# A change to a kernel

A Trainium2 kernel in raw Bass. Each change is traced through the code before it is run; then its result is given, and at the end why.

## The inputs

From the reference program:

~~~python
D_MODEL = 1024
BATCH = 1
SEQ = 256
DEPTH = 2
MEM_LEN = 256
CONV_CH = D_MODEL // 4
CONV_WIDTH = 31
CONV_PAD = (CONV_WIDTH - 1) // 2
DIFF_HEADS = 4
DIFF_W = D_MODEL // 2
DIFF_DV = DIFF_W // DIFF_HEADS
DIFF_DH = DIFF_DV // 2
DIFF_QK_W = DIFF_HEADS * 2 * DIFF_DH
MEM_HEADS = 4
MEM_W = D_MODEL // 4
MEM_DH = MEM_W // MEM_HEADS
MIX_W = CONV_CH + DIFF_W + MEM_W
IN_W = 2 * CONV_CH + 2 * DIFF_QK_W + DIFF_W + MEM_W
D_FF = 4 * D_MODEL
N_BUCKETS = 32
MAX_DISTANCE = 128
Q_BLOCK = 128
ALPHA = (2.0 * DEPTH) ** 0.25
BETA = (8.0 * DEPTH) ** -0.25
LN_EPS = 1e-5
DEPTH_2 = 1
CHUNK = 64
EPS = 1e-6
ATTN_HEADS = 16
HEAD_DIM = 64
Q_RANK = 256
KV_RANK = 128
IDX_HEADS = 16
IDX_DIM = 64
TOPK_MAX = 256
NUM_BUCKETS = 32
D_INNER = 2 * D_MODEL
SSD_HEADDIM = 64
SSD_HEADS = D_INNER // SSD_HEADDIM
SSD_GROUPS = 8
D_STATE = 128
CONV_W = 4
CONV_DIM = D_INNER + 2 * SSD_GROUPS * D_STATE
D_FF_2 = -(-8 * D_MODEL // (3 * 256)) * 256
IN_COLS = int(sum(IN_SIZES))
def setup_inputs(seed=0):
    out = dict(first_inputs(seed))
    for name, value in second_inputs(seed + 1).items():
        if name != "x":
            out[name + "_2"] = value
    return out
def setup_inputs(seed=0):
    import zlib
    import numpy as np
    out = dict(_drawn_inputs(seed))
    spreads = {}
    factors = {'conv_b': 7.12,
     'conv_ln_g': 8.0,
     'conv_ln_b': 8.0,
     'lambda_q1': 3.715,
     'lambda_k1': 3.048,
     'lambda_q2': 4.105,
     'lambda_k2': 4.213,
     'diff_norm_g': 8.0,
     'post_norm_mix_2': 3.797,
     'pre_norm_ffn_2': 2.833,
     'post_norm_ffn_2': 4.113,
     'q_norm_2': 5.859,
     'kv_norm_2': 8.0,
     'rel_bias_2': 4.253,
     'kidx_norm_2': 6.589,
     'conv_b_2': 8.0,
     'd_skip_2': 3.568,
     'ssd_norm_2': 4.002}
    for name, (base, spread) in spreads.items():
        noise = np.random.default_rng([zlib.crc32(name.encode()), seed]).standard_normal(out[name].shape)
        drawn = base * np.exp(spread * noise) if base else spread * noise
        out[name] = __import__('jax').numpy.asarray(drawn.astype(out[name].dtype))
    for name, factor in factors.items():
        out[name] = (out[name] * factor).astype(out[name].dtype)
    return out
~~~

## The kernel

This version passes the check below. Parts that the changes do not touch are left out, as marked.

~~~python
from contextlib import ExitStack
import numpy as np
import concourse.bass as bass
from concourse import mybir
ALU = mybir.AluOpType
ACT = mybir.ActivationFunctionType
F32 = mybir.dt.float32
I32 = mybir.dt.int32
X = mybir.AxisListType.X
P = 128
T = 256
TT = T // P
D = 1024
DC = D // P
DEPTH = 2
FF = 4 * D
FC = FF // P
# ... lines 18 to 22 left out
RING = 3
ACCS = 4
UCOLS = 512
UROWS = 8
LAYER_UNITS = 30
# ... lines 28 to 30 left out
H, Q = T // 2, UCOLS // 2
UP_UNITS, DOWN_UNITS = FF // UCOLS, 2 * (FF // (UROWS * P))
FFN_UNITS = UP_UNITS + DOWN_UNITS
GROUPS = UP_UNITS + 2
# ... lines 35 to 66 left out
SSD_HEADS = 32
# ... lines 68 to 74 left out
KEPT = 384
# ... lines 76 to 91 left out
BLOCK_UNITS = block_units()
EARLY_BIAS = 3
BIAS_END = (2, 4, 6, 12, 14, 16, 18, 20)
def tail_units():
    names = [parts[0][0] for parts in BLOCK_UNITS]
    first_z = names.index("w_o_ssd_2") - INNER // UCOLS
    tail, group = [], 0
    for n in range(first_z, len(BLOCK_UNITS)):
        name, k0, kn = BLOCK_UNITS[n][0][:3]
        depth = {"w_o_ssd_2": 2 * DC, "w_ffn_out_2": FC2}.get(name, DC)
        tail.append((n, group, kn // 2, k0 == 0, k0 + kn == depth))
        group += k0 + kn == depth
# ... lines 104 to 111 stand in the diff
def arrived(n):
    before = 16 * DEPTH * LAYER_UNITS // RING
    return before + 16 * sum(len(BLOCK_UNITS[m]) for m in range(n % RING, n + 1, RING))
class Steps:
    def __init__(self, engine, semaphore):
        self.engine, self.semaphore, self.n = engine, semaphore, 0
# ... lines 118 to 125 left out
def build(nc, a, out, stop=None):
    with ExitStack() as ctx:
        def sb(name, shape, dt=F32):
            return ctx.enter_context(nc.sbuf_tensor(name, shape, dt))
        def sem(name):
            return ctx.enter_context(nc.semaphore(name))
        ring = sb("ring", [P, RING, UROWS, UCOLS])
        ident = sb("ident", [P, P])
# ... lines 134 to 142 left out
        ysq = sb("ysq", [P, DC, T])
        st = sb("st", [P, 2, T])
        stw = sb("stw", [P, 2, T])
        hid = sb("hid", [P, FC, T])
# ... lines 147 to 150 left out
        mid = sb("mid", [P, 24, T])
# ... lines 152 to 162 left out
        tri = sb("tri", [P, KEPT])
# ... lines 164 to 187 left out
        dtv = sb("dtv", [P, TT, SSD_HEADS])
        dte = sb("dte", [P, TT, SSD_HEADS])
        dtp = sb("dtp", [P, TT, SSD_HEADS])
        da = sb("da", [P, TT, SSD_HEADS])
        acum = sb("acum", [P, TT, SSD_HEADS])
# ... lines 193 to 204 left out
        sgb, gtmp, ya, yb = mid[:, 0:8, :], mid[:, 8:12, :], mid[:, 16:24, :], mid[:, 8:16, :]
# ... lines 206 to 231 left out
        acc = [ctx.enter_context(nc.psum_tensor(f"acc{i}", [P, 2, T], F32)) for i in range(ACCS)]
        scr = [ctx.enter_context(nc.psum_tensor(f"scr{i}", [P, 2, T], F32)) for i in range(2)]
        ptb = ctx.enter_context(nc.psum_tensor("ptb", [P, 4, P], F32))
        pvw = ctx.enter_context(nc.psum_tensor("pvw", [P, 4, P], F32))
        pvb = pvw[:, 0:2, :]
        pv_z = pvw[:, :, :].rearrange("p (h a) b -> p h (a b)", h=2)
        def flat12(t):
            return t.rearrange("p a b -> p (a b)").rearrange("p (i k n) -> p i k n", i=3, k=4)
# ... lines 240 to 251 left out
        quads = big[:, 24:32, :].rearrange("p (s a) t -> p s (a t)", s=8)
        tail_t = [flat12(t) for t in (big[:, 0:12, :], big[:, 12:24, :])]
        ffn_t = [flat12(t) for t in (mid[:, 0:12, :], mid[:, 12:24, :])]
        sz = [b.rearrange("p a t -> p (a t)").rearrange("p (k t) -> p k t", t=H) for b in (
            pt[:, 0, :, :], kiz[:, :, :], ysq[:, 6:8, :], pt[:, 1, :, :])]
        sys_ = [halves3(b, 4) for b in (ysq[:, 0:6, :], y[:, 0:6, :])]
        mix2 = hid[:, 0:8, :]
        smix = hid[:, 8:16, :].rearrange("p a b -> p (a b)").rearrange("p (i k t) -> p i k t", i=4, k=4)
        shid2 = [halves3(b, kn) for b, kn in ((hid[:, 0:6, :], 4), (hid[:, 6:12, :], 4), (hid[:, 24:29, :], 3))]
        ydown = y[:, :, :].rearrange("p a b -> p (a b)").rearrange("p (t h d) -> p t h d", t=TT, h=2)
        ygain = x[:, :, :].rearrange("p a b -> p (a b)").rearrange("p (t h d) -> p t h d", t=TT, h=2)
# ... lines 263 to 268 stand in the diff
        ymix = ysq[:, :, :].rearrange("p a b -> p (a b)").rearrange("p (t h d) -> p t h d", t=TT, h=2)
        xn = hid[:, 24:32, :].rearrange("p a b -> p (a b)").rearrange("p (t h d) -> p t h d", t=TT, h=2)
        squared_x = work[:, 0:2, :].rearrange("p a b -> p (a b)")
        ssq_mix, ssum_mix, rmix = dte[:, 0, 0:8].rearrange("p (t i) -> p t i", t=TT), dte[:, 1, 0:TT], dte[:, 1, TT:2 * TT]
        ssq_x, ssum_x, rx = da[:, 0, 0:4].rearrange("p (t i) -> p t i", t=TT), da[:, 1, 0:TT], da[:, 1, TT:2 * TT]
        early_banks = [b[:, :, :].rearrange("p a b -> p (a b)") for b in (scr[0], scr[1], ptb, pvw)]
        turn_banks = [acc[0], acc[1], scr[0], ptb[:, :, :].rearrange("p (i a) b -> p i (a b)", i=2)]
        squared = ysq[:, 0, :]
        ssq, ssum, rdown = dtv[:, 0, 0:8].rearrange("p (t i) -> p t i", t=TT), dtv[:, 1, 0:TT], dtv[:, 1, TT:2 * TT]
# ... lines 278 to 286 left out
        loaded = [sem(f"loaded{i}") for i in range(RING)]
        used = sem("used")
        filled = sem("filled")
        drained = sem("drained")
# ... lines 291 to 315 left out
        t_ready, t_free, sx_ready, sh_ready = map(sem, ("t_ready", "t_free", "sx_ready", "sh_ready"))
        ma_full, mb_full, mc_full, mz_full = map(sem, ("ma_full", "mb_full", "mc_full", "mz_full"))
        ma_free, mb_free, mc_free, mz_free = map(sem, ("ma_free", "mb_free", "mc_free", "mz_free"))
        c_step, relu_done = sem("c_step"), sem("relu_done")
# ... lines 320 to 325 left out
        i_full, relu_ready, relu_used = map(sem, ("i_full", "relu_ready", "relu_used"))
        pre_used, silu_done = sem("pre_used"), sem("silu_done")
        dt_sum, dt_exp, dt_log, da_ready = map(sem, ("dt_sum", "dt_exp", "dt_log", "da_ready"))
        cb_full, cb_free, ab_full, d_ready, dexp_ready, m_ready = map(sem, (
            "cb_full", "cb_free", "ab_full", "d_ready", "dexp_ready", "m_ready"))
# ... lines 331 to 337 stand in the diff
            "mixsq_ready", "mixsum_ready", "rmix_ready", "xsqt_ready", "xsum_ready", "rx_ready"))
        units = layer_units()
        block = ctx.enter_context(nc.Block())
        def rows_of(name, dram):
            return dram.rearrange("(r p) -> r p", p=P)
        SMALL_DMAS = len(LAYER_ROWS) + len(SHARED_ROWS) + 4
        @block.sync
        def _(sp):
            sp.sem_inc(used, RING)
            def layer_unit(l, n):
                name, k0, kn, c0, cn = units[n]
                s = n % RING
# ... lines 350 to 352 left out
                sp.dma_start(ring[:, s, 0:kn, 0:cn], src.rearrange("o (k p) n -> p (o k) n", p=P)).then_inc(loaded[s], 16)
            sp.dma_start(ident[:, :], a["k_ident"]).then_inc(ident_in, 16)
            sp.dma_start(mtok, a["mem"][0].rearrange("(t p) d -> p t d", p=P)).then_inc(mem_in, 16)
            sp.wait_ge(used, 1)
            for i, arrived_half in enumerate((mem_half_in, loaded[0])):
                src = a["w_mem_kv"][0, i * 4 * P:(i + 1) * 4 * P, :]
                sp.dma_start(ring[:, 0, 4 * i:4 * i + 4, :], src.rearrange("(k p) n -> p k n", p=P)).then_inc(arrived_half, 16)
# ... lines 360 to 378 left out
            for n, parts in enumerate(BLOCK_UNITS):
                s = n % RING
                sp.wait_ge(used, DEPTH * LAYER_UNITS + n + 1)
                flat = ring[:, s].rearrange("p k n -> p (k n)")
                for name, k0, kn, c0, cn, at_col in parts:
                    if name == "w_uv_2":
                        sp.dma_start(flat[:, 0:1024].rearrange("p (h d) -> p h d", d=64),
                                     a[name].rearrange("h c d -> c h d")).then_inc(loaded[s], 16)
# ... lines 387 to 389 left out
                    sp.dma_start(dst, src).then_inc(loaded[s], 16)
# ... lines 391 to 396 left out
        def _(pool):
            pool.wait_ge(loaded[0], 16)
# ... lines 399 to 405 left out
            for g in range(4):
                pool.dma_start(posk[32 * g:32 * g + 32, :], positions[:, 64 * g:64 * g + 64].broadcast_to([32, 64])).then_inc(pos_in, 16)
            pool.dma_start(posq, positions.broadcast_to([P, T])).then_inc(pos_in, 16)
# ... lines 409 to 413 left out
            for h in range(4):
                pool.dma_start(strips[h * P * 2 * T:(h + 1) * P * 2 * T].rearrange("(p j) -> p j", p=P),
                               strip_rows[h:h + 1, :].broadcast_to([P, 2 * T])).then_inc(bias_out, 16)
# ... lines 417 to 422 left out
            for l in range(DEPTH):
# ... lines 424 to 438 left out
                for q in range(4):
                    a11, a12 = hid[:, 8 * q:8 * q + 4, 0:H], hid[:, 8 * q + 4:8 * q + 8, 0:H]
                    a21, a22 = hid[:, 8 * q:8 * q + 4, H:T], hid[:, 8 * q + 4:8 * q + 8, H:T]
                    s1, s2, s4 = sh[:, q % 2, 0], sh[:, q % 2, 1], sh[:, q % 2, 2]
                    base = 16 * l + 4 * q
# ... lines 444 to 446 left out
                    pool.tensor_tensor(s1, a21, a22, ALU.add).then_inc(sh_ready, 1)
                    pool.wait_ge(sh_ready, base + 1)
                    pool.tensor_tensor(a21, a11, a21, ALU.subtract).then_inc(sh_ready, 1)
                    pool.tensor_tensor(s2, s1, a11, ALU.subtract).then_inc(sh_ready, 1)
                    pool.wait_ge(sh_ready, base + 3)
                    pool.tensor_tensor(s4, a12, s2, ALU.subtract).then_inc(sh_ready, 1)
            def token_sums2(base, a11, a12, a21, a22, s1, s2, s3, s4):
                pool.tensor_tensor(s1, a21, a22, ALU.add).then_inc(sh_ready, 1)
                pool.wait_ge(sh_ready, base + 1)
                pool.tensor_tensor(s3, a11, a21, ALU.subtract).then_inc(sh_ready, 1)
                pool.tensor_tensor(s2, s1, a11, ALU.subtract).then_inc(sh_ready, 1)
                pool.wait_ge(sh_ready, base + 3)
# ... lines 459 to 471 left out
        def _(act):
# ... lines 473 to 486 left out
            def full():
                act.wait_ge(filled, bank[0] + 1)
                bank[0] += 1
                return acc[(bank[0] - 1) % ACCS]
# ... lines 491 to 552 left out
            for l in range(DEPTH):
                bank[0] = 0
                def full():
                    act.wait_ge(filled, l * LAYER_ACCS + HEAD_ACCS + bank[0] + 1)
                    bank[0] += 1
                    return acc[(bank[0] - 1) % ACCS]
# ... lines 559 to 630 left out
                for t in range(TT):
# ... lines 632 to 638 left out
                    for c in range(4):
                        act.activation(x[:, c, t * P:(t + 1) * P], back_low[:, c * P:(c + 1) * P], ACT.Identity,
                                       scale=pc[:, 32 + c:33 + c], bias=pc[:, 40 + c:41 + c]).then_inc(xlow_ready, 1)
# ... lines 642 to 652 left out
                def ada_scale(j):
                    n = ADA_AT[j]
                    act.wait_ge(loaded[n % RING], 16 * (LAYER_UNITS // RING * l + n // RING + 1))
                    for k in range(DC):
                        act.activation(ring[:, n % RING, k, :], ring[:, n % RING, k, :], ACT.Copy, scale=silc[:, 1, k:k + 1]).then_inc(ada_scaled, 1)
# ... lines 658 to 670 left out
                act.activation(mod[:, l:l + 1, :].rearrange("p o c -> p (o c)"),
                               ptb[:, 0, 0:24], ACT.Copy).then_inc(ada_back, 1)
                first_bank(UP_UNITS + 1)
                for t in range(TT):
                    act.wait_ge(mean2_ready, TT * l + t + 1)
                    steps.link(act.activation(rs0[:, t:t + 1], mv[:, t, 1:2], ACT.Ln, bias=LN_EPS))
                    act.activation(rs0[:, t:t + 1], rs0[:, t:t + 1], ACT.Exp, scale=-0.5).then_inc(tok2_rstd, 1)
# ... lines 678 to 680 left out
                for t in range(TT):
                    act.wait_ge(back2_low_full, TT * l + t + 1)
                    for c in range(4):
                        act.activation(x[:, c, t * P:(t + 1) * P], back2[t][0][:, c * P:(c + 1) * P], ACT.Identity,
                                       scale=pc[:, 48 + c:49 + c], bias=pc[:, 56 + c:57 + c]).then_inc(x2low_ready, 1)
# ... lines 686 to 689 left out
            def copied(dst, src, func=ACT.Copy, **more):
                act.activation(dst, src, func, **more).then_inc(drained, 1)
            def own_drain():
                act.wait_ge(drained, DONE + bank[0])
            def inverse_rms2(n, scale=1.0, eps=RMS_EPS):
                act.wait_ge(ms_full, n)
                act.activation(stw[:, 0, :], ms, ACT.Ln, scale=scale, bias=eps).then_inc(ms_ln, 1)
                act.wait_ge(ms_ln, n)
                act.activation(stw[:, 1, :], stw[:, 0, :], ACT.Exp, scale=-0.5).then_inc(rstd_ready, 1)
# ... lines 699 to 712 left out
            for j in range(4):
                act.activation(ysq[:, 2 * j:2 * j + 2, :], x[:, 2 * j:2 * j + 2, :], ACT.Square).then_inc(xsq_ready, 1)
# ... lines 715 to 729 left out
            for i in range(2):
# ... lines 731 to 734 left out
                act.activation(latr[i], latr[i], ACT.Exp, scale=-0.5).then_inc(lat_rstd, 1)
            for ci in range(EARLY_BIAS, 8):
                bias_back(ci)
                if ci == EARLY_BIAS:
                    act.wait_ge(turn_full, 4)
                    for n in range(4):
                        act.activation(xtok_h[:, n // 2, n % 2, :], early_banks[n], ACT.Copy).then_inc(xn_low, 1)
# ... lines 742 to 746 left out
            def index_relu(p):
                act.wait_ge(i_full, p + 1)
                for m in range(2):
# ... lines 750 to 752 left out
                    act.activation(relu2[:, n % 4], scr[m][:, :, :], ACT.Relu).then_inc(relu_ready, 1)
# ... lines 754 to 758 left out
            def output_back2(i):
                act.wait_ge(o_full, DEPTH * STEPS + i + 1)
                t, j = i // 8, i % 8
                act.activation(q2[:, 2 * j:2 * j + 2, t * P:(t + 1) * P], pvb[:, :, :], ACT.Copy).then_inc(o_drained, 1)
# ... lines 763 to 769 left out
            for b2 in range(16):
                if b2 >= FIRST2:
                    slot2(2 * (b2 - FIRST2))
                    slot2(2 * (b2 - FIRST2) + 1)
                b = full()
# ... lines 775 to 797 stand in the diff
            def decays(g):
                for u in range(2):
                    act.wait_ge(d_ready, 2 * g + u + 1)
                    act.activation(dec[:, 2 * u:2 * u + 2, :], dec[:, 2 * u:2 * u + 2, :], ACT.Exp).then_inc(dexp_ready, 1)
            decays(0)
            for g in range(SSD_GROUPS):
                b = full()
                if g < 4:
                    copied(sgb[:, 2 * g:2 * g + 2, :], b[:, :, :], ACT.Tanh, scale=0.5)
# ... lines 807 to 814 left out
            def first_bank2(k):
                act.wait_ge(ma_full, TAIL_G + k + 1)
                act.wait_ge(mz_free, TAIL_G + k + 1)
                act.activation(quads[:, 6:8, :], acc[2 * ((k + 1) % 2)][:, :, :], ACT.Copy).then_inc(ma_free, 1)
            def combined(k):
                act.wait_ge(mz_free, TAIL_G + k + 2)
# ... lines 821 to 827 left out
            def square_z(k):
                act.wait_ge(zy_ready, k + 1)
                act.activation(hid[:, 4 * k:4 * k + 4, :], ys[:, 4 * k:4 * k + 4, :], ACT.Square).then_inc(zsq_ready, 1)
            def row_out(n):
                act.wait_ge(row_full, n + 1)
                act.activation(gain_rows[n // 2][:, n % 2, :], back_high, ACT.Copy, scale=float(D)).then_inc(row_back, 1)
# ... lines 834 to 841 left out
            def row_rstd(total, total_ready, out_ap, out_sem):
                act.wait_ge(total_ready, 1)
                steps.link(act.activation(out_ap, total, ACT.Ln, scale=1.0 / D, bias=RMS_EPS))
                act.activation(out_ap, out_ap, ACT.Exp, scale=-0.5).then_inc(out_sem, 1)
# ... lines 846 to 872 left out
            for h in range(2):
                act.activation(xn[:, 0, h, :], otok_h[:, 0, h, :], ACT.Copy, scale=rx[:, 0:1]).then_inc(xn_low, 1)
# ... lines 875 to 880 left out
            for j in range(FC2 // 2):
# ... lines 882 to 885 left out
                act.activation(ztmp[:, j % 2], quads[:, 0:5:4, :], ACT.Silu).then_inc(gate_done, 1)
# ... lines 887 to 893 left out
        def _(dve):
# ... lines 895 to 897 left out
            dve.sem_inc(mb_free, 2)
            dve.sem_inc(mc_free, 2)
            dve.sem_inc(mz_free, 1)
# ... lines 901 to 905 left out
            for m in range(2):
                dve.wait_ge(mem_full, m + 1)
                j = 2 * m + 1
                dve.tensor_copy(memT[:, 2 * j:2 * j + 2, :], scr[m][:, :, :]).then_inc(mem_copied, 1)
# ... lines 910 to 986 left out
            def weight_sums(u):
                n = FFN_AT[u]
                w, t, base = ring[:, n % RING], tsum[u % 2], 4 * (FFN_UNITS * l + u)
                b11, b12, b21, b22 = w[:, 0:4, 0:Q], w[:, 0:4, Q:], w[:, 4:8, 0:Q], w[:, 4:8, Q:]
# ... lines 991 to 999 left out
            def token_sums():
                dve.wait_ge(xlow_ready, DC * (l + 1))
                dve.wait_ge(xhigh_ready, DC * (l + 1))
                a11, a12, a21, a22 = x[:, 0:4, 0:H], x[:, 4:8, 0:H], x[:, 0:4, H:T], x[:, 4:8, H:T]
# ... lines 1004 to 1011 left out
            def combine(g, top_done=None):
                s = 1 - g % 2
                before = GROUPS * l + g
# ... lines 1015 to 1066 left out
            for l in range(DEPTH):
# ... lines 1068 to 1129 left out
                for u in range(FFN_UNITS):
# ... lines 1131 to 1138 left out
                    elif u >= FFN_UNITS - 2:
# ... lines 1140 to 1148 left out
                        dve.wait_ge(mz_free, GROUPS * l + UP_UNITS + h + 2)
# ... lines 1150 to 1161 left out
            def bank_out(n):
                dve.wait_ge(drained, DONE + n)
# ... lines 1164 to 1244 left out
            for b2 in range(16):
# ... lines 1246 to 1249 left out
                if b2 >= FIRST2:
                    for i in range(2):
                        k = 2 * (b2 - FIRST2) + i
                        if k < STEPS2:
                            logits2(k)
# ... lines 1255 to 1271 stand in the diff
                for u in range(2):
                    dve.wait_ge(ab_full, 2 * g + u + 1)
                    for m in range(2):
                        h = 4 * g + 2 * u + m
                        ts(dec[:, 2 * u + m, 0:T], scr[u][:, m, :], acum[:, 0, h:h + 1], 0.0, ALU.subtract, ALU.min)
                        ins = ts(dec[:, 2 * u + m, T:KEPT], scr[u][:, m, P:T], acum[:, 1, h:h + 1], 0.0, ALU.subtract, ALU.min)
# ... lines 1278 to 1288 left out
                    ins.then_inc(m_ready, 1)
            differences(0)
            matrices(0)
            for g in range(SSD_GROUPS):
                if g + 1 < SSD_GROUPS:
# ... lines 1294 to 1305 stand in the diff
                    if i == 0:
                        steps.mark(ins)
                ins.then_inc(ys_ready, 1)
            steps.sync()
            dve.wait_ge(ys_ready, SSD_GROUPS)
            def unit_sums(m, t):
                n, k, kn, first, last = TAIL[m]
                w, base = ring[:, n % RING], TAIL_T + 4 * m
                b11, b12, b21, b22 = w[:, 0:kn, 0:Q], w[:, 0:kn, Q:], w[:, kn:2 * kn, 0:Q], w[:, kn:2 * kn, Q:]
                dve.wait_ge(loaded[n % RING], arrived(n))
                if m >= 2 and not TAIL[m - 2][4]:
                    dve.wait_ge(t_free, DEPTH * (DOWN_UNITS - 2) + long_units_before(m - 1))
                tt(t[:, 0, 0:kn], b12, b11, ALU.subtract).then_inc(t_ready, 1)
                tt(b12, b22, b12, ALU.subtract).then_inc(t_ready, 1)
                dve.wait_ge(t_ready, base + 1)
# ... lines 1321 to 1345 stand in the diff
                combine2(k, in_quad(0), in_quad(1), in_quad(4), in_quad(5))
            def combine2_tokens(k, h, which):
                s, before = (k + 1) % 2, TAIL_G + k
                flat = quads[:, :, :]
                dve.wait_ge(ma_free, before + 3)
                dve.wait_ge(mb_full, before + 1)
                tt(ydown[:, 0, h, 0:Q], flat[:, 6, :], acc[2 * s + 1][:, 0, :], ALU.add)
                tt(flat[:, 1, :], flat[:, 6, :], acc[2 * s + 1][:, 1, :], ALU.add).then_inc(mb_free, 1)
                dve.wait_ge(mb_free, before + 3)
                dve.wait_ge(mc_full, before + 1)
                tt(flat[:, 2:4, :], flat[:, 1:2, :].broadcast_to([P, 2, T]), scr[s][:, :, :], ALU.add).then_inc(c_step, 1)
                dve.wait_ge(c_step, 2 * before + 1)
                tt(ydown[:, 1, h, Q:], flat[:, 2, :], scr[s][:, 1, :], ALU.add).then_inc(mc_free, 1)
                tt(ydown[:, 0, h, Q:], flat[:, 3, :], flat[:, 7, :], ALU.add).then_inc(c_step, 1)
                dve.wait_ge(mz_full, before + 1)
                tt(ydown[:, 1, h, 0:Q], flat[:, 2, :], pv_z[:, 0, :], ALU.add).then_inc(mz_free, 1)
                dve.wait_ge(c_step, 2 * before + 2)
                dve.wait_ge(mz_free, before + 2)
# ... lines 1364 to 1392 left out
            a11, a12, a21, a22 = ys[:, 8:12, 0:H], ys[:, 12:16, 0:H], ys[:, 8:12, H:T], ys[:, 12:16, H:T]
            tt(sys_[1][:, 0], a21, a22, ALU.add).then_inc(sh_ready, 1)
            dve.wait_ge(sh_ready, 41)
            tt(a21, a11, a21, ALU.subtract).then_inc(sh_ready, 1)
            tt(sys_[1][:, 1], sys_[1][:, 0], a11, ALU.subtract).then_inc(sh_ready, 1)
            dve.wait_ge(sh_ready, 43)
            tt(sys_[1][:, 2], a12, sys_[1][:, 1], ALU.subtract).then_inc(sh_ready, 1)
            unit_sums(5, tail_t[1])
            def mixed_half(h, i):
# ... lines 1402 to 1405 left out
                tt(mix2[:, c:c + 4, half], v, ya[:, c:c + 4, half], ALU.add).then_inc(mix2_ready, 1)
            unit_sums(6, tail_t[0])
            for n, width in enumerate((8, 4, 2)):
                if n:
                    dve.wait_ge(zsum_ready, n)
                tt(hid[:, 0:width, :], hid[:, 0:width, :], hid[:, width:2 * width, :], ALU.add).then_inc(zsum_ready, 1)
# ... lines 1412 to 1420 left out
            dve.wait_ge(mz_free, TAIL_G + G_SSD + 2)
# ... lines 1422 to 1426 left out
            dve.wait_ge(c_step, 2 * (TAIL_G + G_SSD + 1) + 2)
            mixed_half(1, 0)
            combine2_last(G_SSD + 1, in_quad(4))
            dve.wait_ge(mz_free, TAIL_G + G_SSD + 3)
            mixed_half(1, 1)
            def token_sums3(base, src, dst):
                a11, a12, a21, a22 = src[:, 0:4, 0:H], src[:, 4:8, 0:H], src[:, 0:4, H:T], src[:, 4:8, H:T]
                tt(dst[:, 0], a21, a22, ALU.add).then_inc(sx_ready, 1)
                tt(dst[:, 2], a11, a21, ALU.subtract).then_inc(sx_ready, 1)
                dve.wait_ge(sx_ready, base + 1)
                tt(dst[:, 1], dst[:, 0], a11, ALU.subtract).then_inc(sx_ready, 1)
                dve.wait_ge(sx_ready, base + 3)
                tt(dst[:, 3], a12, dst[:, 1], ALU.subtract).then_inc(sx_ready, 1)
# ... lines 1440 to 1496 left out
        def _(pe):
            bank = [0]
            units_done = [0]
            to_release = [0]
            def mm(dst, w, m, start, stop):
                ins = pe.matmul(dst, w, m, start=start, stop=stop, skip_group_check=True)
                if to_release[0] and not stop:
                    to_release[0] -= 1
                    ins.then_inc(used, 1)
                return ins
# ... lines 1507 to 1627 left out
            def seven(w, t, t_base, group, s, z, z_first, z_wait, a11, a12, a22, s_of, s_sem, s_base, order, first, last,
                      written=(None, None), a22_ready=None, tokens=False):
                kn = a11.shape[1]
                for m in order:
                    if m == "m1":
                        if first:
                            pe.wait_ge(ma_free, group + 1)
                        product(w[:, 0:kn, 0:Q], a11, acc[2 * s][:, 0, :], first, last, written[0], tokens)
                    elif m == "m2":
                        if first:
                            pe.wait_ge(mb_free, group + 1)
                        product(w[:, kn:2 * kn, 0:Q], a12, acc[2 * s + 1][:, 0, :], first, last, written[1], tokens)
                    elif m == "m3":
                        pe.wait_ge(s_sem, s_base + 4)
                        ins = product(w[:, kn:2 * kn, Q:], s_of[3], acc[2 * s][:, 1, :], False, last, None, tokens)
                        if last:
                            ins.then_inc(ma_full, 1)
                    elif m == "m6":
                        pe.wait_ge(t_ready, t_base + 3)
                        pe.wait_ge(s_sem, s_base + 3)
                        ins = product(t[:, 1, 0:kn], s_of[1], acc[2 * s + 1][:, 1, :], False, last, None, tokens)
                        if last:
                            ins.then_inc(mb_full, 1)
                    elif m == "m5":
                        pe.wait_ge(t_ready, t_base + 1)
                        pe.wait_ge(s_sem, s_base + 1)
                        if first:
                            pe.wait_ge(mc_free, group + 1)
                        product(t[:, 0, 0:kn], s_of[0], scr[s][:, 1, :], first, last, None, tokens)
                    elif m == "m7":
                        pe.wait_ge(t_ready, t_base + 2)
                        pe.wait_ge(s_sem, s_base + 2)
                        ins = product(w[:, 0:kn, Q:], s_of[2], scr[s][:, 0, :], False, last, None, tokens)
                        if last:
                            ins.then_inc(mc_full, 1)
                    else:
                        pe.wait_ge(t_ready, t_base + 4)
                        if a22_ready is not None:
                            pe.wait_ge(a22_ready[0], a22_ready[1])
                        if z_wait:
                            pe.wait_ge(mz_free, group + 1)
                        ins = product(t[:, 2, 0:kn], a22, z, z_first, last, None, tokens)
                        ins.then_inc(mz_full if last else t_free, 1)
# ... lines 1671 to 1678 left out
            usual, opening = ("m1", "m3", "m2", "m6", "m5", "m7", "m4"), ("m1", "m2", "m4", "m5", "m7", "m6", "m3")
            for l in range(DEPTH):
# ... lines 1681 to 1683 left out
                def free_bank():
                    pe.wait_ge(drained, done + bank[0] + 1)
                    bank[0] += 1
                    return acc[(bank[0] - 1) % ACCS]
                def ready(n):
                    pe.wait_ge(drained, done + ACCS + n)
                def next_unit():
                    n = units_done[0]
                    pe.wait_ge(loaded[n % RING], 16 * (LAYER_UNITS // RING * l + n // RING + 1))
                    units_done[0] += 1
                    return ring[:, n % RING]
                def features(w, tiles, moving, written=None):
                    for j in range(0, len(tiles), 2):
                        b = free_bank()
                        for i, c in enumerate(tiles[j:j + 2]):
                            for k in range(DC):
                                if written is not None and j == 0 and i == 0:
                                    pe.wait_ge(written[0], written[1] + k + 1)
                                ins = mm(b[:, i, :], w[:, k, c * P:(c + 1) * P], moving[:, k, :], k == 0, k == DC - 1)
                        ins.then_inc(filled, 1)
# ... lines 1704 to 1875 left out
            def next_unit():
                n = units_done[0]
                pe.wait_ge(loaded[n % RING], arrived(n))
                units_done[0] += 1
                return ring[:, n % RING]
            def mean_squares(semaphore, first, per, src, chunks, which=0, col=0, b=None, last=True):
# ... lines 1882 to 1887 left out
                if last:
                    ins.then_inc(filled, 1)
# ... lines 1890 to 1895 left out
            def bias_part(b, ci, t, parts):
                flat = b[:, :, :].rearrange("p a b -> p (a b)")
# ... lines 1898 to 1901 left out
            def bias_products(ci, tiles=range(TT)):
                pe.wait_ge(step_ready, ci + 1)
                for t in tiles:
                    bias_part(free_bank(), ci, t, range(8)).then_inc(filled, 1)
# ... lines 1906 to 1910 left out
            pe.wait_ge(ma_free, GROUPS * DEPTH + 2)
            pe.wait_ge(mb_free, GROUPS * DEPTH + 2)
# ... lines 1913 to 1921 left out
            bias_part(b, 2, 0, range(4, 8)).then_inc(filled, 1)
# ... lines 1923 to 1930 left out
            ins.then_inc(filled, 1)
# ... lines 1932 to 1939 left out
            mm(free_bank()[:, 0, :], ones[0:64, 2, :], latsq[1][0:64, 1, :], True, True).then_inc(filled, 1)
# ... lines 1941 to 1948 left out
            ins.then_inc(filled, 1)
            b = free_bank()
            mm(b[64:128, 0, :], ident[0:64, 0:64], kiz[0:64, 0, :], True, True).then_inc(filled, 1)
# ... lines 1952 to 1963 left out
            for n in (8, 16):
                w = next_unit().rearrange("p k n -> p (k n)")
                for j in range(0, n, 2):
# ... lines 1967 to 1971 left out
                    ins.then_inc(filled, 1)
# ... lines 1973 to 1990 left out
            for b2 in range(16):
# ... lines 1992 to 1994 left out
                for i in range(2):
# ... lines 1996 to 2005 left out
                    c = 2 * (b2 % 2) + i
                    for k in range(DC):
                        ins = mm(b[:, i, :], w[:, k, c * P:(c + 1) * P], y[:, k, :], k == 0, k == DC - 1)
                    if i:
# ... lines 2010 to 2022 stand in the diff
                b = free_bank()
                for h in range(4 * j, 4 * j + 4):
# ... lines 2025 to 2052 stand in the diff
                    for i in range(4):
                        ins = pe.transpose(flat[:, i * P:(i + 1) * P], xbc[:, 4 * j + i, t * P:(t + 1) * P], ident[:, :])
                    ins.then_inc(filled, 1)
            def decay_products(g):
                if g >= 1:
                    pe.wait_ge(cb_free, g)
                flat = ptb[:, :, :].rearrange("p a b -> p (a b)")
                mm(flat[:, 0:T], xbc[:, 16 + g, 0:P], xbc[:, 24 + g, :], True, True)
                mm(flat[:, T:KEPT], xbc[:, 16 + g, P:T], xbc[:, 24 + g, P:T], True, True).then_inc(cb_full, 1)
                if g >= 1:
                    pe.wait_ge(d_ready, 2 * g)
                for m in range(2):
                    for u in range(2):
                        rows, h = slice(SSD_HEADS * u, SSD_HEADS * (u + 1)), 4 * g + 2 * u + m
# ... lines 2067 to 2073 stand in the diff
                    w = next_unit()
                features(w, [2 * (g % 2), 2 * (g % 2) + 1], y)
                if g % 2:
                    to_release[0] += 1
                if g + 1 < SSD_GROUPS:
# ... lines 2079 to 2085 stand in the diff
                    for half, i, h in halves:
                        mm(b[half, q // 2, :], xtok2[:, 0, 64 * h:64 * h + 64], mat[:, g % 2, i, 0:T], True, False)
                    for half, i, h in halves:
                        ins = mm(b[half, q // 2, P:T], xtok2[:, 1, 64 * h:64 * h + 64], mat[:, g % 2, i, T:KEPT], False, True)
                ins.then_inc(filled, 1)
            def tail_unit(m, t, a11, a12, a22, s_of, s_sem, s_base, order, written=(None, None), a22_ready=None, tokens=False):
                n, k, kn, first, last = TAIL[m]
                assert units_done[0] == n
                w = next_unit()
                seven(w, t, TAIL_T + 4 * m, TAIL_G + k, (k + 1) % 2, pv_z[:, 0, :], first, first, a11, a12, a22, s_of, s_sem, s_base, order,
                      first, last, written, a22_ready, tokens)
                to_release[0] += 1
            def gain_half(n):
                pe.wait_ge(diag_ready, n // 2 + 1)
                pe.wait_ge(row_back, n)
                if n == 1:
                    pe.wait_ge(ms_ln, 2)
                for c in range(4):
                    ins = mm(back_high[:, c * P:(c + 1) * P], ones[:, 0, :], gain_diags[n // 2][:, 4 * (n % 2) + c, :], c == 0, c == 3)
# ... lines 2105 to 2114 stand in the diff
                    m, c = 4 + 2 * h + q, 8 * q
                    pe.wait_ge(gy_ready, c + 8)
                    tail_unit(m, tail_t[m % 2], ys[:, c:c + 4, 0:H], ys[:, c + 4:c + 8, 0:H], ys[:, c + 4:c + 8, H:T],
                              [sys_[q][:, 0], sys_[q][:, 1], ys[:, c:c + 4, H:T], sys_[q][:, 2]], sh_ready, 36 + 4 * q, usual)
                    if m != 5:
                        gain_half((0, None, 1, 2)[m - 4])
                if h == 0:
                    pe.wait_ge(row_back, 1)
                    mean_squares2(zsum_ready, 2, 2, hid, 2, which=3)
            pe.wait_ge(mix2_ready, 3)
            for h in range(2):
                tail_unit(8 + h, tail_t[h], mix2[:, 0:4, 0:H], mix2[:, 4:8, 0:H], mix2[:, 4:8, H:T], [smix[:, i] for i in range(4)],
# ... lines 2127 to 2129 left out
            pe.wait_ge(ma_free, TAIL_G + G_OUT + 3)
# ... lines 2131 to 2152 left out
def constants():
# ... lines 2154 to 2180 left out
    tri = np.concatenate([query >= key, query[:, :P] >= key], 1).astype(np.float32)
    group = np.arange(P)[:, None, None] // 32 == np.arange(4)[None, :, None]
    return {"k_tri": tri, "k_lo": np.tile(lo, 4)[:, None].copy(), "k_diff": np.tile(diff, (1, 4)),
# ... lines 2184 to 2197 left out
~~~

## The check

Each version is built for the chip and then run in the instruction-level simulator with its race detector on. The run must end, and the outputs must be finite and agree with the reference within bounds. A version can fail by a data race, a semaphore race, a deadlock, NaN or inf, wrong values, a read of memory that it has not written, or a refusal by the build. The simulator fills memory that was never written with NaN and refuses most reads of bytes that still belong to an earlier tile. The race detector takes semaphore waits and drains, with what follows from them, as order. Queue order serves between TensorE's matmuls and transposes, except in the row-tile case below; on another engine it does not order a compute instruction's write after an earlier compute instruction's read, whatever the distance. It also counts as data races, when nothing orders them, two engines on one PSUM bank and 32-partition quadrant, reads included; two matmuls from different row tiles of one tiling mode into one bank and quadrant; and two Pool instructions in which different Q7 cores both read or both write the same 16 partitions, the cores being counted from each operand's start partition. A wait on an engine's compute instruction covers its earlier compute instructions. Most reads of SBUF or PSUM bytes last written under another tensor's name are refused, padding included.

## Change 1, to the kernel above

~~~diff
--- before.py
+++ after.py
@@ -104,8 +104,10 @@
     return tail
 TAIL = tail_units()
 G_Z, G_SSD, G_OUT, G_IN, G_DOWN = 0, 4, 6, 8, 19
-TAIL_T = 4 * DEPTH * FFN_UNITS
-TAIL_G = DEPTH * GROUPS
+ATTN_OUT = [parts[0][0] for parts in BLOCK_UNITS].index("w_o_attn_2")
+ATTN_T = 4 * DEPTH * FFN_UNITS
+TAIL_T = ATTN_T + 8
+TAIL_G = DEPTH * GROUPS + 2
 assert TAIL[-1][1] == G_DOWN + 1
 def long_units_before(n):
     return sum(not unit[4] for unit in TAIL[:n])
@@ -263,6 +265,9 @@
         otok_h = otok.rearrange("p t (h d) -> p t h d", h=2)
         gain_row = work[:, 8:12, :].rearrange("p a b -> p (a b)").rearrange("p (h d) -> p h d", h=2)
         xtok_h = ygain
+        attn_t = [flat12(t) for t in (hid[:, 0:12, :], hid[:, 16:28, :])]
+        sattn = mid[:, 0:8, :].rearrange("p a b -> p (a b)").rearrange("p (i k t) -> p i k t", i=4, k=4)
+        attn_quads = mid[:, 8:16, :]
         mix_row = pt[:, :, :, :].rearrange("p i a b -> p (i a b)").rearrange("p (h d) -> p h d", h=2)
         gain_rows = [mix_row, gain_row]
         gain_diags = [mid[:, 8 + 4 * i:12 + 4 * i, :].rearrange("p a (i n) -> p (a i) n", n=P) for i in range(2)]
@@ -331,7 +336,7 @@
         gate_used, ys_ready, zy_ready, zsq_ready, gy_ready, mix2_ready = map(sem, (
             "gate_used", "ys_ready", "zy_ready", "zsq_ready", "gy_ready", "mix2_ready"))
         xres_ready, hf_ready = sem("xres_ready"), sem("hf_ready")
-        zsum_ready, ada_scaled = sem("zsum_ready"), sem("ada_scaled")
+        zsum_ready, ada_scaled, sattn_ready = sem("zsum_ready"), sem("ada_scaled"), sem("sattn_ready")
         row_full, row_back, xn_low, xn_high, turn_full, h2_low, h2_high = map(sem, (
             "row_full", "row_back", "xn_low", "xn_high", "turn_full", "h2_low", "h2_high"))
         mixsq_ready, mixsum_ready, rmix_ready, xsqt_ready, xsum_ready, rx_ready = map(sem, (
@@ -775,23 +780,25 @@
                 if b2 >= 2:
                     act.wait_ge(pre_used, b2 - 1)
                 copied(pre[:, b2 % 2, :, TAPS2 - 1:], b[:, :, :])
-            b = full()
-            copied(dtv[:, :, :], b[:, :, 0:SSD_HEADS])
+            copied(dtv[:, 0, :], full()[:, 0, 0:SSD_HEADS])
             for j in range(4):
-                copied(ysq[:, 2 * j:2 * j + 2, :], full()[:, :, :])
+                copied(ysq[:, 2 * j:2 * j + 2, :], full()[:, :, :], scale=0.5)
+            copied(dtv[:, 1, :], full()[:, 0, 0:SSD_HEADS])
             act.wait_ge(dt_sum, 1)
             steps.link(act.activation(dte[:, :, :], dte[:, :, :], ACT.Exp, scale=-1.0))
             act.activation(dte[:, :, :], dte[:, :, :], ACT.Ln, bias=1.0).then_inc(dt_log, 1)
             for q in range(4):
                 act.wait_ge(pre_used, 4 * (q + 1))
                 act.activation(xbc[:, 8 * q:8 * q + 8, :], xbc[:, 8 * q:8 * q + 8, :], ACT.Silu).then_inc(silu_done, 1)
-            for j in range(4):
-                copied(ya[:, 2 * j:2 * j + 2, :], full()[:, :, :], scale=0.5)
-                if j == 1:
-                    copied(acum[:, :, :], full()[:, :, 0:SSD_HEADS])
-                if j == 3:
+            for u in range(2):
+                k = u - 2
+                act.wait_ge(ma_full, TAIL_G + k + 1)
+                act.wait_ge(mz_free, TAIL_G + k + 1)
+                act.activation(attn_quads[:, 6:8, :], acc[2 * ((k + 1) % 2)][:, :, :], ACT.Copy).then_inc(ma_free, 1)
+            copied(acum[:, :, :], full()[:, :, 0:SSD_HEADS])
+            for t in range(TT):
+                if t:
                     copied(acumT, full()[0:2 * SSD_HEADS, 0, :])
-            for t in range(TT):
                 for j in range(4):
                     copied(xtok2[:, t, 512 * j:512 * j + 512], full()[:, :, :].rearrange("p a b -> p (a b)"))
             act.preload_act_table_set("exp_and_others")
@@ -1255,17 +1262,61 @@
                         if 0 <= k - 1 < STEPS2:
                             attention(k - 1)
                         conv2(b2 - 1, range(i * TAPS2 // 2, (i + 1) * TAPS2 // 2))
+            def combine2(k, c11, c12, c21, c22, flat=quads):
+                s, before = (k + 1) % 2, TAIL_G + k
+                dve.wait_ge(ma_free, before + 3)
+                dve.wait_ge(mb_full, before + 1)
+                tt(c11, flat[:, 6, :].rearrange("p (a t) -> p a t", t=H), acc[2 * s + 1][:, 0, :].rearrange("p (a t) -> p a t", t=H), ALU.add)
+                tt(flat[:, 1, :], flat[:, 6, :], acc[2 * s + 1][:, 1, :], ALU.add).then_inc(mb_free, 1)
+                dve.wait_ge(mb_free, before + 3)
+                dve.wait_ge(mc_full, before + 1)
+                tt(flat[:, 2:4, :], flat[:, 1:2, :].broadcast_to([P, 2, T]), scr[s][:, :, :], ALU.add).then_inc(c_step, 1)
+                dve.wait_ge(c_step, 2 * before + 1)
+                tt(c22, flat[:, 2, :].rearrange("p (a t) -> p a t", t=H), scr[s][:, 1, :].rearrange("p (a t) -> p a t", t=H), ALU.add)\
+                    .then_inc(mc_free, 1)
+                tt(c12, flat[:, 3, :].rearrange("p (a t) -> p a t", t=H), flat[:, 7, :].rearrange("p (a t) -> p a t", t=H), ALU.add)\
+                    .then_inc(c_step, 1)
+            def combine2_last(k, c21, flat=quads):
+                dve.wait_ge(mz_full, TAIL_G + k + 1)
+                tt(c21, flat[:, 2, :].rearrange("p (a t) -> p a t", t=H), pv_z[:, 0, :].rearrange("p (a t) -> p a t", t=H), ALU.add)\
+                    .then_inc(mz_free, 1)
+            def attn_sums(u):
+                n, t, base = ATTN_OUT + u, attn_t[u], ATTN_T + 4 * u
+                w = ring[:, n % RING]
+                b11, b12, b21, b22 = w[:, 0:4, 0:Q], w[:, 0:4, Q:], w[:, 4:8, 0:Q], w[:, 4:8, Q:]
+                dve.wait_ge(loaded[n % RING], arrived(n))
+                tt(t[:, 0], b12, b11, ALU.subtract).then_inc(t_ready, 1)
+                tt(b12, b22, b12, ALU.subtract).then_inc(t_ready, 1)
+                dve.wait_ge(t_ready, base + 1)
+                tt(t[:, 1], b22, t[:, 0], ALU.subtract).then_inc(t_ready, 1)
+                dve.wait_ge(t_ready, base + 3)
+                tt(t[:, 2], b21, t[:, 1], ALU.subtract).then_inc(t_ready, 1)
             conv2(15)
-            bank_out(51)
+            attn_sums(0)
+            bank_out(55)
+            a11, a12, a21, a22 = ysq[:, 0:4, 0:H], ysq[:, 4:8, 0:H], ysq[:, 0:4, H:T], ysq[:, 4:8, H:T]
+            tt(sattn[:, 0], a21, a22, ALU.add).then_inc(sattn_ready, 1)
+            tt(sattn[:, 2], a11, a21, ALU.subtract).then_inc(sattn_ready, 1)
+            bank_out(56)
             dtb = per_head[:, 0:1, :].broadcast_to([P, TT, SSD_HEADS])
             steps.link(tt(dtv[:, :, :], dtv[:, :, :], dtb, ALU.add))
             stt(dte[:, :, :], dtv[:, :, :], -1.0, dtv[:, :, :], ALU.mult, ALU.max).then_inc(dt_sum, 1)
+            dve.wait_ge(sattn_ready, 1)
+            tt(sattn[:, 1], sattn[:, 0], a11, ALU.subtract).then_inc(sattn_ready, 1)
+            dve.wait_ge(sattn_ready, 3)
+            tt(sattn[:, 3], a12, sattn[:, 1], ALU.subtract).then_inc(sattn_ready, 1)
+            attn_sums(1)
             dve.wait_ge(dt_log, 1)
             steps.link(stt(dtp[:, :, :], dtv[:, :, :], 0.0, dte[:, :, :], ALU.max, ALU.add))
             dve.wait_ge(dt_exp, 1)
             stt(da[:, :, :], dtp[:, :, :], -1.0, expa[:, :].unsqueeze(1).broadcast_to([P, TT, SSD_HEADS]), ALU.mult, ALU.mult)\
                 .then_inc(da_ready, 1)
-            bank_out(58)
+            for u in range(2):
+                k, c = u - 2, 4 * u
+                dve.wait_ge(mz_free, TAIL_G + k + 1)
+                combine2(k, ya[:, c:c + 2, 0:H], ya[:, c + 2:c + 4, 0:H], ya[:, c:c + 2, H:T], ya[:, c + 2:c + 4, H:T], attn_quads)
+                combine2_last(k, ya[:, c:c + 2, H:T], attn_quads)
+            bank_out(57)
             def differences(g):
                 dve.wait_ge(cb_full, g + 1)
                 tt(cbm[:, g % 2, :], ptb[:, :, :].rearrange("p a b -> p (a b)")[:, 0:KEPT], tri[:, :], ALU.mult).then_inc(cb_free, 1)
@@ -1294,12 +1345,12 @@
                     dve.wait_ge(m_ready, 2 * g + 2)
                     differences(g + 1)
                 if g >= 4:
-                    bank_out(69 + 2 * g + 1)
+                    bank_out(66 + 2 * g + 1)
                     pair = slice(2 * (g - 4), 2 * (g - 4) + 2)
                     stt(ya[:, pair, :], gtmp[:, 2 * (g % 2):2 * (g % 2) + 2, :], 1.0, ya[:, pair, :], ALU.add, ALU.mult).then_inc(gate_used, 1)
                 if g + 1 < SSD_GROUPS:
                     matrices(g + 1)
-                bank_out(69 + 2 * g + 2)
+                bank_out(66 + 2 * g + 2)
                 for i in range(2):
                     c = 2 * g + i
                     ins = stt(ys[:, c, :], xbc[:, c, :], dskip[:, c:c + 1], ys[:, c, :], ALU.mult, ALU.add)
@@ -1321,25 +1372,6 @@
                 tt(t[:, 1, 0:kn], b22, t[:, 0, 0:kn], ALU.subtract).then_inc(t_ready, 1)
                 dve.wait_ge(t_ready, base + 3)
                 tt(t[:, 2, 0:kn], b21, t[:, 1, 0:kn], ALU.subtract).then_inc(t_ready, 1)
-            def combine2(k, c11, c12, c21, c22):
-                s, before = (k + 1) % 2, TAIL_G + k
-                flat = quads[:, :, :]
-                dve.wait_ge(ma_free, before + 3)
-                dve.wait_ge(mb_full, before + 1)
-                tt(c11, flat[:, 6, :].rearrange("p (a t) -> p a t", t=H), acc[2 * s + 1][:, 0, :].rearrange("p (a t) -> p a t", t=H), ALU.add)
-                tt(flat[:, 1, :], flat[:, 6, :], acc[2 * s + 1][:, 1, :], ALU.add).then_inc(mb_free, 1)
-                dve.wait_ge(mb_free, before + 3)
-                dve.wait_ge(mc_full, before + 1)
-                tt(flat[:, 2:4, :], flat[:, 1:2, :].broadcast_to([P, 2, T]), scr[s][:, :, :], ALU.add).then_inc(c_step, 1)
-                dve.wait_ge(c_step, 2 * before + 1)
-                tt(c22, flat[:, 2, :].rearrange("p (a t) -> p a t", t=H), scr[s][:, 1, :].rearrange("p (a t) -> p a t", t=H), ALU.add)\
-                    .then_inc(mc_free, 1)
-                tt(c12, flat[:, 3, :].rearrange("p (a t) -> p a t", t=H), flat[:, 7, :].rearrange("p (a t) -> p a t", t=H), ALU.add)\
-                    .then_inc(c_step, 1)
-            def combine2_last(k, c21):
-                dve.wait_ge(mz_full, TAIL_G + k + 1)
-                tt(c21, quads[:, 2, :].rearrange("p (a t) -> p a t", t=H), pv_z[:, 0, :].rearrange("p (a t) -> p a t", t=H), ALU.add)\
-                    .then_inc(mz_free, 1)
             def in_quad(i):
                 return quads[:, i, :].rearrange("p (a t) -> p a t", t=H)
             def combine2_quad(k):
@@ -2010,13 +2042,13 @@
                         ins.then_inc(filled, 1)
                 if b2 % 2:
                     to_release[0] += 1
-            w = next_unit()
-            b = free_bank()
-            for t in range(TT):
+            w_dt = next_unit()
+            def time_steps(t):
+                b = free_bank()
                 for k in range(DC):
-                    ins = mm(b[:, t, 0:SSD_HEADS], y[:, k, t * P:(t + 1) * P], w[:, k, 0:SSD_HEADS], k == 0, k == DC - 1)
-            ins.then_inc(filled, 1)
-            to_release[0] += 1
+                    ins = mm(b[:, 0, 0:SSD_HEADS], y[:, k, t * P:(t + 1) * P], w_dt[:, k, 0:SSD_HEADS], k == 0, k == DC - 1)
+                ins.then_inc(filled, 1)
+            time_steps(0)
             w = next_unit().rearrange("p k n -> p (k n)")
             pe.wait_ge(o_drained, DEPTH * STEPS + STEPS2 + 1)
             for j in range(4):
@@ -2025,28 +2057,31 @@
                     half = 64 * (h % 2)
                     ins = mm(b[half:half + 64, h // 2 % 2, :], w[:, 64 * h:64 * h + 64], q2[:, h, :], True, True)
                 ins.then_inc(filled, 1)
-            to_release[0] += 1
-            ready(55)
+            time_steps(1)
+            to_release[0] += 2
+            ready(56)
             for u in range(2):
                 w = next_unit()
-                for j in range(2):
-                    features(w, [2 * j, 2 * j + 1], ysq)
+                k = u - 2
+                seven(w, attn_t[u], ATTN_T + 4 * u, TAIL_G + k, (k + 1) % 2, pv_z[:, 0, :], True, True, ysq[:, 0:4, 0:H], ysq[:, 4:8, 0:H],
+                      ysq[:, 4:8, H:T], [sattn[:, i] for i in range(4)], sattn_ready, 0, usual if u else opening, True, True)
                 to_release[0] += 1
-                if u == 0:
-                    pe.wait_ge(da_ready, 1)
-                    b = free_bank()
-                    mm(b[:, 0, 0:SSD_HEADS], tri[:, 0:P], da[:, 0, :], True, True)
-                    mm(b[:, 1, 0:SSD_HEADS], tri[:, P:T], da[:, 0, :], True, False)
-                    mm(b[:, 1, 0:SSD_HEADS], tri[:, 0:P], da[:, 1, :], False, True).then_inc(filled, 1)
-                else:
-                    ready(58)
+            pe.wait_ge(da_ready, 1)
+            pe.wait_ge(ma_free, TAIL_G + 2)
+            pe.wait_ge(mb_free, TAIL_G + 2)
+            b = free_bank()
+            mm(b[:, 0, 0:SSD_HEADS], tri[:, 0:P], da[:, 0, :], True, True)
+            mm(b[:, 1, 0:SSD_HEADS], tri[:, P:T], da[:, 0, :], True, False)
+            mm(b[:, 1, 0:SSD_HEADS], tri[:, 0:P], da[:, 1, :], False, True).then_inc(filled, 1)
+            pe.wait_ge(silu_done, 4)
+            for t in range(TT):
+                if t:
+                    ready(57)
                     b = free_bank()
                     for rows in (slice(0, SSD_HEADS), slice(SSD_HEADS, 2 * SSD_HEADS)):
-                        for t in range(TT):
-                            ins = mm(b[rows, 0, t * P:(t + 1) * P], acum[:, t, :], ident[:, :], True, True)
+                        for i in range(TT):
+                            ins = mm(b[rows, 0, i * P:(i + 1) * P], acum[:, i, :], ident[:, :], True, True)
                     ins.then_inc(filled, 1)
-            pe.wait_ge(silu_done, 4)
-            for t in range(TT):
                 for j in range(4):
                     b = free_bank()
                     flat = b[:, :, :].rearrange("p a b -> p (a b)")
@@ -2067,7 +2102,8 @@
                         one = ident[rows, SSD_HEADS * u + h:SSD_HEADS * u + h + 1].broadcast_to([SSD_HEADS, P])
                         ins = mm(scr[u][:, m, :], one, acumT[rows], True, True)
                 ins.then_inc(ab_full, 2)
-            ready(61)
+            ready(62)
+            pe.wait_ge(mc_free, TAIL_G + 2)
             decay_products(0)
             for g in range(SSD_GROUPS):
                 if g % 2 == 0:
@@ -2079,7 +2115,7 @@
                     decay_products(g + 1)
                 pe.wait_ge(m_ready, 2 * g + 2)
                 if g == 0:
-                    ready(69)
+                    ready(66)
                 b = free_bank()
                 for q in range(0, 4, 2):
                     halves = [(slice(64 * i, 64 * i + 64), q + i, 4 * g + q + i) for i in range(2)]
@@ -2105,10 +2141,10 @@
                 ins.then_inc(row_full, 1)
             pe.wait_ge(cb_free, SSD_GROUPS)
             pe.wait_ge(d_ready, 2 * SSD_GROUPS)
-            ready(84)
+            ready(81)
             for m in range(4):
                 if m == 1:
-                    ready(85)
+                    ready(82)
                 tail_unit(m, tail_t[m % 2], y[:, 0:4, 0:H], y[:, 4:8, 0:H], y[:, 4:8, H:T], sz, sh_ready, 32, usual)
             for h in range(2):
                 for q in range(2):
~~~

### Trace

1. Hunks in order.
   - Constants: `ATTN_OUT`, `ATTN_T`; `TAIL_T` grows by 8 and `TAIL_G` by 2.
   - Views: `attn_t` on `hid` 0:12 and 16:28, `sattn` on `mid` 0:8, `attn_quads` on `mid` 8:16.
   - Semaphore `sattn_ready`.
   - ACT: dt copied in two banks, `ysq` scaled by 0.5, `ya` copies replaced by two `ma_full`/`ma_free` copies, `acumT` moved between the `xtok2` halves.
   - DVE: `combine2` and `combine2_last` moved up with a `flat` argument, `attn_sums`, sattn sums, two combines, new bank counts.
   - PE: `time_steps`, two `seven` calls, moved acum and acumT products, waits on `ma_free`, `mb_free`, `mc_free`, new counts.

2. Bank numbers. Before: dt 51, `ysq` 52-55, two `ya` 56-57, acum 58, two `ya` 59-60, acumT 61, `xtok2` 62-69, last bank 69+16=85. After: dt0 51, `ysq` 52-55, dt1 56, acum 57, `xtok2` 58-61, acumT 62, `xtok2` 63-66, last 82. ACT's `full()` order is the same: dt0, four `ysq`, dt1, acum, four, acumT, four. So `bank_out(55)`, `bank_out(56)`, `bank_out(57)`, `ready(56)`, `ready(57)`, `ready(62)`, `ready(66)` and `66 + 2 * g` each name the right bank, and 84/85 become 81/82.

3. Does the shift by 3 break the tail's bank choice? Bank n is `acc[(n-1)%4]`. The last bank was 85, in acc[0]; it is now 82, in acc[1]. Tail unit 0 has k=0, s=1 and uses acc[2] and acc[3]; unit 1 has s=0 and comes after `ready(82)`. Both old and new last banks lie in the s=0 pair.

4. Group counters. GROUPS is 10, DEPTH 2, so the new groups are 20 and 21 and the tail starts at 22. `mz_free` starts at 1 (`dve.sem_inc(mz_free, 1)`) and stands at 21 after 20 groups, so `z_wait` at 21 and ACT's wait at 21 are met. `mb_free` and `mc_free` start at 2 and stand at 22. ACT's initial increment of `ma_free` is not printed, but PE's `GROUPS * DEPTH + 2` wait at block start shows 22. Each new group adds one to the `ma`, `mb`, `mc`, `mz` counters and two to `c_step`: 40 becomes 44, which is 2*TAIL_G. `t_ready` gains 8, which is TAIL_T - ATTN_T. `t_free` gains nothing, because `last` is True and m4 increments `mz_full`.

5. `seven` trip u=0: k=-2, `(k+1)%2`=1, so acc[2], acc[3], scr[1]. Order opening: m1, m2, m4, m5, m7, m6, m3. Each bank's first product has start, and m6, m3, m7 follow theirs without start. The Trainium skill on PSUM says a start clears the bank's bits, so those overwrite their columns. Trip u=1: acc[0], acc[1], scr[0], and m4 waits `mz_free` 22, which u=0's `combine2_last` gives.

6. Are those banks free of earlier readers? acc: `ready(56)`. scr and pvw: before the uv products PE waits `o_drained` for all STEPS2 steps; outputs depend on probabilities, which come after the reads of scr. That chain closes both.

7. Leaving the groups. Bank 57 is acc[0]. PE waits `ma_free` 24 (both ACT copies) and `mb_free` 24 (on the second DVE reader of acc[2s+1], covering the first). scr is next written in `decay_products(0)`, behind `mc_free` 24; that increment sits on the c22 add, after the `flat[:, 2:4]` add. pvw is next written by tail unit 0 behind `mz_free` 23, which is 1+22.

8. Ring and deadlock. Let dt be unit d. The uv unit is d+1, attention output d+2 and d+3. Unit n needs n-2 releases beyond the initial 3, i.e. units through n-3. Loading d+2 needs d-1, released by `time_steps(0)`, whose k=0 is not stop. Loading d+3 needs d; uv products all stop, and `to_release[0] += 2` follows `time_steps(1)`. The next unstopped products are m1 of u=0. The body of `product` is not printed; the tail's releases rest on it likewise. m1 waits only `ready(56)`, the loaded unit and `ma_free` 21, none needing DVE's `attn_sums(1)`. So DVE, waiting for d+3, is fed. Holding dt past uv therefore makes no cycle.

9. DVE order: `attn_sums(0)`, `bank_out(55)`, s1, s3, `bank_out(56)`, dt, s2, s4, `attn_sums(1)`, dt_log, da, combines. ACT drains 55 and 56 before it waits `dt_sum`; its silu waits only `pre_used` 16, from `conv2` already run; then `ma_full` 21 needs products whose inputs DVE has finished. PE's `da_ready` comes after both `seven` calls, and DVE reaches da before the combines. No cycle.

10. Sums. `sattn` increments go s1, s3, s2, s4; `seven` waits base+1 for s_of[0], +2 for s_of[2], +3 for [1], +4 for [3]. They agree. In `attn_sums`, m7 uses rewritten b12 at +2, m6 t1 at +3, m4 t2 at +4. The rewrite of b12 directly follows its read on DVE; the Trainium skill says a next Vector op does not start until the pipe empties, though it warns this is no visibility fence for read-after-write, and here it is write-after-read, the pair `unit_sums` has too. The reads of t0 and t1 are behind waits at base+1 and base+3.

11. Reuse of `attn_quads` between trips. ACT writes 6:8 for u=1 after `mz_free` 22, which covers the c12 add reading flat 7. DVE itself waits `mz_free` 22 before combining, covering reads of flat 2 and 3. ACT's `gtmp` (`mid` 8:12) comes after `d_ready`, past the combines; `sgb` (`mid` 0:8, over sattn) comes after a PE bank filled later than both `seven` calls.

12. Values. Output quadrants: c11 and c12 take tokens 0:H with columns c:c+2 and c+2:c+4; c22 and c21 take H:T. All of `ya` 0:8 is written. Moving 0.5 from `ya` to `ysq` is linear. DVE's later gate read of `ya` follows its waits on `m_ready`, which cover the earlier adds.

13. Is `hid` 0:12 free at `attn_sums(0)`? The wait on `loaded` implies PE has passed the whole projection loop, by the release in `time_steps(0)`. Where q2, mat and xtok2 live is left out; mat and xtok2 are written only after PE passes the `seven` calls, and `hid` 16:28 is written after `bank_out(56)`. Of these three only q2's place could hurt, and no printed line puts it in 0:12.

14. Moved reads: `silu_done` 4 now precedes every transpose; acum is copied before `ready(57)`; `decay_products` reads acumT after `ready(62)`. `combine2` is defined before all its uses.

15. Forecast: nothing found fails. The riskiest new access is the early write of `hid` 0:12, closed as far as printed by the `loaded` wait; next, PE's reuse of acc[0] for acum, closed by `ma_free` and `mb_free` at TAIL_G + 2. A pass is expected, with a race in unprinted aliasing as the remaining danger.

Verdict before the run: it passes the check (chance of passing: 80 in 100).

### Result

The version passed the check. It also gave the right result on a Trainium2 chip.

## Why change 1 passed

A near version failed with a data race:

~~~text
PsumBankConflict: PSUM bank conflict (core 0): PE WRITE(acc3) and the earlier Activation READ(acc3) both use PSUM bank 3, partitions 0-31, and nothing orders them: the earlier instruction is Activation instruction #599 and engine PE is only synchronized with Activation instructions through #598.
Prior Instruction I-1519 : ACT Activation wait:S[filled]>=108 out=[dt.float32@dtv_set+32:[[64, 128], [1, 32]]] in=[dt.float32@acc3_set:[[512, 128], [1, 32]], 0, 1, 0] func=ActivationFunctionType.Copy  update:S[drained]++1
[cut]
~~~

From that version to this one:

~~~diff
--- before.py
+++ after.py
@@ -2060,5 +2060,5 @@
             time_steps(1)
             to_release[0] += 2
-            ready(55)
+            ready(56)
             for u in range(2):
                 w = next_unit()
~~~

The weak point is the first PE write into `acc[3]` after the dt copies. Splitting dt over two banks makes the second one number 56, and (56-1)%4 = 3. Step u=0 has k=-2, so s=1 and `seven` writes `acc[2]` and `acc[3]`. Bank 55 is `acc[2]`, so `ready(55)` covers only the writers of `acc[2]`, m1 and m3. `ready(56)` also makes PE wait for `copied(dtv[:, 1, :], full()[:, 0, 0:SSD_HEADS])`.

The near version had `ready(55)`. Its message names that copy: Activation #599, reading acc3 and writing `dtv_set+32`, with PE synchronized only through #598. The PE instruction is not named. It is likely m2: its `pe.wait_ge(mb_free, group + 1)` is at 21, and `mb_free` already stands at 22 from earlier groups, so it says nothing of the copy. m6, the other `acc[3]` writer, waits for `sattn_ready` 3, which DVE raises only after `bank_out(56)`.

The deciding rule, in the check and in the Trainium skill's PSUM page, is that two engines on one bank and quadrant must be ordered, reads included. The passing version ran correctly on the chip. The near version on a chip: not run.

The trace in hindsight. The forecast was right. Step 6 decided it with "acc: `ready(56)`", on the numbering of step 2; it did not spell out that bank 56 is `acc[3]`. Step 15 ranked `hid` and the reuse of `acc[0]` above this wait.

Step 10 is false in "does not start until the pipe empties": the VectorE page adds that a next op that is not held starts earlier. The `b12` rewrite therefore was not closed by that sentence; the pass shows only that the checker reported nothing.

Steps 6 (probability chain), 8 (`product` body), 11 (`gtmp` write) and 13 (where q2 lies) rested on left-out lines. The pass settles those doubts for the checker, and the chip run gave right values.

To carry over. When a change adds a rotating PSUM bank before code that writes those banks directly, map the last number drained to its bank by the modulus, and check that the wait reaches it, since the group semaphores do not count those drains.
